# A change to a kernel

A Trainium2 kernel in raw Bass. Each change is traced through the code before it is run; then its result is given, and at the end why.

## The inputs

From the reference program:

~~~python
D_MODEL = 1024
BATCH = 1
SEQ = 1024
DEPTH = 2
CHUNK = 64
HEAD_DIM = 64
N_MIXERS = 2
SWA_Q_HEADS = 16
SWA_KV_HEADS = 4
SWA_WINDOW = 128
SWA_WIN_CHUNKS = SWA_WINDOW // CHUNK
FOX_HEADS = 16
FOX_QBLOCK = 128
D_FF = -(-8 * D_MODEL // (3 * 256)) * 256
ROPE_THETA = 10000.0
RMS_EPS = 1e-6
NEG_INF = -1e30
N_A_LAYERS = (DEPTH + 1) // 2
N_B_LAYERS = DEPTH // 2
kernel_name = "hybrid_swa_sink_fox_trunk"
_drawn_inputs = setup_inputs
def setup_inputs(seed: int = 0) -> dict:
    key = jax.random.key(seed)
    ks = jax.random.split(key, 16)
    f32 = jnp.float32
    D = D_MODEL
    swa_in_w = (SWA_Q_HEADS + 2 * SWA_KV_HEADS) * HEAD_DIM
    fox_in_w = 3 * FOX_HEADS * HEAD_DIM + FOX_HEADS
    x = jax.random.normal(ks[0], (BATCH, SEQ, D), f32)
    norm_mix = 1.0 + 0.05 * jax.random.normal(ks[1], (DEPTH, D), f32)
    norm_ffn = 1.0 + 0.05 * jax.random.normal(ks[2], (DEPTH, D), f32)
    swa_w_in = jax.random.normal(ks[3], (N_A_LAYERS, D, swa_in_w), f32) * D ** -0.5
    swa_sinks = jax.random.normal(ks[4], (N_A_LAYERS, SWA_Q_HEADS), f32)
    swa_w_out = jax.random.normal(ks[5], (N_A_LAYERS, SWA_Q_HEADS * HEAD_DIM, D), f32) * (SWA_Q_HEADS * HEAD_DIM) ** -0.5
    fox_w_in = jax.random.normal(ks[6], (N_B_LAYERS, D, fox_in_w), f32) * D ** -0.5
    fox_f_bias = (jnp.linspace(1.0, 6.0, FOX_HEADS, dtype=f32)[None, :]
                  + 0.1 * jax.random.normal(ks[7], (N_B_LAYERS, FOX_HEADS), f32))
    fox_w_out = jax.random.normal(ks[8], (N_B_LAYERS, FOX_HEADS * HEAD_DIM, D), f32) * (FOX_HEADS * HEAD_DIM) ** -0.5
    ffn_w_gate_up = jax.random.normal(ks[9], (DEPTH, D, 2 * D_FF), f32) * D ** -0.5
    ffn_w_down = jax.random.normal(ks[10], (DEPTH, D_FF, D), f32) * D_FF ** -0.5
    norm_final = 1.0 + 0.05 * jax.random.normal(ks[11], (D,), f32)
    return {"x": x, "norm_mix": norm_mix, "norm_ffn": norm_ffn,
            "swa_w_in": swa_w_in, "swa_sinks": swa_sinks, "swa_w_out": swa_w_out,
            "fox_w_in": fox_w_in, "fox_f_bias": fox_f_bias, "fox_w_out": fox_w_out,
            "ffn_w_gate_up": ffn_w_gate_up, "ffn_w_down": ffn_w_down,
            "norm_final": norm_final}
def setup_inputs(seed=0):
    import zlib
    import numpy as np
    out = dict(_drawn_inputs(seed))
    spreads = {}
    factors = {'swa_sinks': 8.0}
    for name, (base, spread) in spreads.items():
        noise = np.random.default_rng([zlib.crc32(name.encode()), seed]).standard_normal(out[name].shape)
        drawn = base * np.exp(spread * noise) if base else spread * noise
        out[name] = __import__('jax').numpy.asarray(drawn.astype(out[name].dtype))
    for name, factor in factors.items():
        out[name] = (out[name] * factor).astype(out[name].dtype)
    return out
~~~

## The kernel

This version passes the check below. Parts that the changes do not touch are left out, as marked.

~~~python
import numpy as np
from contextlib import ExitStack
import concourse.bass as bass
from concourse import mybir
FP32 = mybir.dt.float32
F32R = mybir.dt.float32r
BF16 = mybir.dt.bfloat16
ALU = mybir.AluOpType
ACT = mybir.ActivationFunctionType
AX = mybir.AxisListType
P = 128
SEQ = 1024
D = 1024
KD = D // P
TT = SEQ // P
HALF = SEQ // 2
HD = 64
CHUNK = 64
SWA_Q, SWA_KV = 16, 4
GQ = SWA_Q // SWA_KV
FOX_H = 16
# ... lines 22 to 24 left out
SWA_IN = (SWA_Q + 2 * SWA_KV) * HD // P
FOX_IN = 3 * FOX_H * HD // P
EPS = 1e-6
SCALE = HD ** -0.5
BIG = 1e30
def trunk(nc, x, norm_mix, norm_ffn, swa_w_in, swa_sinks, swa_w_out, fox_w_in, fox_f_bias, fox_w_out,
          w_gate_up, w_down, norm_final, rope, masks, out):
    ctx = ExitStack()
    with ctx:
        base = (nc.sbuf_base + 63) // 64 * 64
        def at(name, kib, shape, dt=FP32):
            return nc.alloc_sbuf_tensor_at(name, shape, dt, offset=base + int(kib * 1024))
        x_t = at("x_t", 0, [P, KD, SEQ])
# ... lines 38 to 41 left out
        h_hi = at("h_hi", 32, [P, KD, SEQ], F32R)
        h_lo = at("h_lo", 64, [P, KD, SEQ], F32R)
# ... lines 44 to 50 left out
        fox_first = [at("fox_first_q_hi", 112, [P, SEQ], F32R), at("fox_first_q_lo", 116, [P, SEQ], F32R),
                     at("fox_first_k", 120, [P, SEQ], F32R), at("fox_first_v_hi", 124, [P, TT, P], F32R),
                     at("fox_first_v_lo", 156, [P, TT, P], F32R)]
        swa_q_hi = [at("swa_q_hi0", 16, [P, 2, SEQ], F32R), at("swa_q_hi1", 64, [P, 2, SEQ], F32R)]
        swa_q_lo = [at("swa_q_lo0", 24, [P, 2, SEQ], F32R), at("swa_q_lo1", 72, [P, 2, SEQ], F32R)]
        swa_k_hi = [at("swa_k_hi0", 192, [P, SEQ], F32R), at("swa_k_hi1", 80, [P, SEQ], F32R)]
        swa_k_lo = [at("swa_k_lo0", 196, [P, SEQ], F32R), at("swa_k_lo1", 84, [P, SEQ], F32R)]
        o_hi = at("o_hi", 96, [P, KD, SEQ], F32R)
        o_lo = at("o_lo", 128, [P, KD, SEQ], F32R)
        hid_hi = at("hid_hi", 96, [P, 8, SEQ], F32R)
        hid_lo = at("hid_lo", 128, [P, 8, SEQ], F32R)
# ... lines 62 to 69 stand in the diff
        w_hi = [at(f"w_hi{i}", 168 + 4 * i, [P, KD, P], F32R) for i in range(2)]
        w_lo = [at(f"w_lo{i}", 176 + 4 * i, [P, KD, P], F32R) for i in range(2)]
        rstd = at("rstd", 184, [P, SEQ])
        ssq = at("ssq", 188, [P, SEQ])
# ... lines 74 to 79 stand in the diff
        small_at = [204 * 1024]
        def small(name, shape, dt=FP32):
# ... lines 82 to 86 left out
        ident = small("ident", [P, P])
# ... lines 88 to 90 left out
        ones = small("ones", [P, P])
        gains = small("gains", [P, 5, KD])
# ... lines 93 to 102 left out
        part_hi = [at(f"part_hi{i}", 136 + 4 * i, [P, SEQ], F32R) for i in range(2)]
        part_lo = [at(f"part_lo{i}", 144 + 4 * i, [P, SEQ], F32R) for i in range(2)]
# ... lines 105 to 108 left out
        psum = nc.alloc_psum_tensor("psum", [P, 8 * HALF], FP32)
        bank = [psum[:, i * HALF:(i + 1) * HALF] for i in range(8)]
        x_scr = nc.dram_tensor("x_scr", [P, KD, SEQ], FP32).ap()
        swa_qk = [nc.dram_tensor(f"swa_qk_{w}", [(SWA_Q + SWA_KV) * HD, SEQ], FP32).ap() for w in ("hi", "lo")]
        swa_v = [nc.dram_tensor(f"swa_v_{w}", [SWA_KV // 2, P, TT, P], FP32).ap() for w in ("hi", "lo")]
        fox_qk = [nc.dram_tensor(f"fox_qk_{w}", [2 * FOX_H * HD, SEQ], FP32).ap() for w in ("hi", "lo")]
        fox_v = [nc.dram_tensor(f"fox_v_{w}", [FOX_H // 2, P, TT, P], FP32).ap() for w in ("hi", "lo")]
        cum_scr = nc.dram_tensor("cum_scr", [FOX_H, SEQ], FP32).ap()
        def sem(name):
            return ctx.enter_context(nc.semaphore(name))
        w_loaded = [sem(f"w_loaded{i}") for i in range(2)]
        w_high = sem("w_high")
# ... lines 121 to 132 stand in the diff
        h_ready = sem("h_ready")
        hi_done = sem("hi_done")
        sq_done = sem("sq_done")
        sq_used = sem("sq_used")
        nat_done = sem("nat_done")
# ... lines 138 to 145 left out
        c_ready = sem("c_ready")
        part_high = sem("part_high")
        part_low = sem("part_low")
        value_high = sem("value_high")
        part_t = sem("part_t")
        stored = [sem(f"stored{i}") for i in range(2)]
# ... lines 152 to 161 left out
        x_stored = sem("x_stored")
# ... lines 163 to 173 left out
        def wait(eng, s, value):
            if not (isinstance(value, int) and value <= 0):
                eng.wait_ge(s, value)
# ... lines 177 to 187 left out
        class Attention:
            def __init__(self, name):
# ... lines 190 to 207 left out
                self.tiles = [(0, 1), (2, 3), (4,), (5,), (6,), (7,)] if self.fox else [(t,) for t in range(TT)]
# ... lines 209 to 215 stand in the diff
                self.unit_fills = sum(self.fills)
                self.groups = TT // 2 if self.fox else TT
# ... lines 218 to 237 left out
        O_BANK = 6
# ... lines 239 to 245 stand in the diff
                return 2 * pi + i // a.steps, i // a.steps, i % a.steps
            return None if last else (2 * pi + 2, 0, i - 2 * a.steps)
        def a_done(a, pi, i, first):
# ... lines 249 to 254 left out
        def rows(e):
            return slice(e * HD, (e + 1) * HD)
# ... lines 257 to 260 left out
        def fox_pieces(blocks, tb, p):
            at0, found = 0, []
# ... lines 263 to 271 left out
        w_in_view = {"swa": swa_w_in[0].rearrange("(k p) n -> p k n", p=P),
# ... lines 273 to 277 left out
        x_view = x[0].rearrange("(t p) d -> t p d", p=P)
        out_view = out[0].rearrange("(t p) d -> t p d", p=P)
        @block.sync
        def _(sp):
            def load_w(c, p, src, n=KD):
                wait(sp, w_split, c - 1)
                sp.dma_start(w_raw[p][:, 0:n, :], src).then_inc(w_loaded[p], 16)
            def strip(view, m):
                return view[:, :, bass.ds(m * P, P)]
# ... lines 287 to 289 left out
            def load_qk(a, u, e):
                hi, lo = a.qk
                wait(sp, a.qk_done, a.steps * (u - 1))
                if a.fox:
                    q_hi, q_lo, k = fox_operands(u, e)[:3]
                    for r in range(2):
                        sp.dma_start(q_hi[rows(r), :].bitcast(FP32), hi[bass.ds(u * HD, HD), :]).then_inc(a.qk_in[e], 16)
                        sp.dma_start(k[rows(r), :].bitcast(FP32), a.qk[r][bass.ds((FOX_H + u) * HD, HD), :])\
                            .then_inc(a.qk_in[e], 16)
                    sp.dma_start(q_lo[rows(0), :].bitcast(FP32), lo[bass.ds(u * HD, HD), :]).then_inc(a.qk_in[e], 16)
# ... lines 300 to 311 stand in the diff
                if a.fox:
                    for src, dst in zip(a.v, fox_operands(u, e)[3:]):
                        sp.dma_start(dst[:, :, :].bitcast(FP32),
                                     src[bass.ds(pi, 1)].rearrange("a p t d -> (a p) t d"))\
# ... lines 316 to 324 left out
            def load_ffn(layer, c0):
                for cg, cd, t0, n in ff_phases(c0):
# ... lines 327 to 329 left out
                    with sp.Fori(0, KD // 2) as i:
                        for p in range(2):
                            load_w(cd + 2 * i + p, p,
                                   dn_view[layer][:, t0:t0 + n, bass.ds((2 * i + p) * P, P)], n)
            def attention_loads(a):
                if a.fox:
                    sp.wait_ge(gate_stored, 16)
# ... lines 337 to 346 stand in the diff
                if not a.fox:
# ... lines 348 to 356 left out
                sp.wait_ge(a.pv_done, a.groups * a.units)
# ... lines 358 to 377 stand in the diff
                load_out_w(C_O0, w_out_view["swa"], i)
            load_ffn(0, C_F0)
            load_w(C_A1, 0, strip(w_in_view["fox"], 0))
# ... lines 381 to 383 left out
            sp.dma_start(wf_raw[:, :, :], w_in_view["fox"][:, :, f0:f0 + FOX_H]).then_inc(gate_in, 16)
            sp.dma_start(f_bias[:, :], fox_f_bias.rearrange("a h -> h a"), allow_slow_non_contiguous=True).then_inc(gate_in, 16)
# ... lines 386 to 393 left out
            for p in range(2):
# ... lines 395 to 401 stand in the diff
                pool.wait_ge(a.inv_done, n + 1)
# ... lines 403 to 408 left out
                else:
                    sc = score[sl][:, :].rearrange("p (g w) -> p g w", g=GQ)
                    nc.gpsimd.tensor_tensor(sc, sc, inv_l[sl][:, :].unsqueeze(2).to_broadcast([P, GQ, 2 * P]),
                                            ALU.mult).then_inc(a.norm_done, 1)
# ... lines 413 to 424 left out
            def sum_squares(c0, k):
                def pair(i, first):
                    for p in range(2):
                        for h in range(2):
                            n = 16 * k + 4 * i + 2 * p + h
                            pool.wait_ge(sq_done, n + 1)
                            wait(pool, sq_used, n)
                            if first and p == 0:
                                nc.gpsimd.tensor_copy(ssq[:, half(h)], sq[h][:, :]).then_inc(sq_used, 1)
                            else:
                                nc.gpsimd.tensor_tensor(ssq[:, half(h)], ssq[:, half(h)], sq[h][:, :], ALU.add)\
                                    .then_inc(sq_used, 1)
                pair(0, True)
                with pool.Fori(1, KD // 2) as i:
                    pair(i, False)
            def rope_cosine(c):
# ... lines 441 to 446 stand in the diff
                rope_cosine(c)
            attention(swa)
# ... lines 449 to 454 left out
        def _(act):
            def high(c, p):
                act.wait_ge(w_loaded[p], 8 * (c - p) + 16)
# ... lines 458 to 482 stand in the diff
                        .then_inc(stored[p], 16)
            def exps(a, u, e, s):
# ... lines 485 to 500 left out
            def probs_high(a, u, e, s):
                g = a.group(s)
                par = g % 2
                wait(act, a.pv_done, a.groups * u + g - 1)
                for j, blocks in enumerate(a.blocks[s]):
# ... lines 506 to 512 left out
                    else:
                        nc.scalar.activation(swa_p_hi[par][:, j, :], tb, ACT.Copy).then_inc(a.ph_done, 1)
# ... lines 515 to 546 left out
            def update(c0, k, store=False, final=False):
                def pair(i, ahead=True):
                    for p in range(2):
                        c = c0 + 2 * i + p
                        m = 2 * i + p
                        for h in range(2):
# ... lines 553 to 555 left out
                            xs = x_t[:, bass.ds(m, 1), half(h)]
                            dst = (x_fin if final else h_hi)[:, bass.ds(m, 1), half(h)]
# ... lines 558 to 574 left out
            def ffn(layer, c0, k):
                for gi, (cg, cd, t0, n) in enumerate(ff_phases(c0)):
                    def pair(j):
                        tile = FT * layer + t0 + j
                        for h in range(2):
                            act.wait_ge(evac_done, 2 * (cg + 2 * j) + h + 1)
# ... lines 581 to 583 left out
                        for h in range(2):
                            act.wait_ge(prod_done, 2 * tile + h + 1)
                            apart(act)
                            nc.scalar.activation(hid_hi[:, bass.ds(j, 1), half(h)], work_b[:, half(h)].unsqueeze(1),
                                                 ACT.Copy).then_inc(hid_hi_done, 1)
# ... lines 589 to 595 left out
                    else:
                        with act.Fori(0, n) as j:
                            pair(j)
                    if gi < len(FF_GROUPS) - 1:
# ... lines 600 to 605 stand in the diff
            act.dma_start(gains[:, 2:3, :], norm_mix[1:2].rearrange("a (k p) -> p a k", p=P), allow_slow_non_contiguous=True).then_inc(const_in, 16)
# ... lines 607 to 641 stand in the diff
            ffn(0, C_F0, 1)
            update(ff_phases(C_F0)[-1][1], 1, store=True)
            norm_root(2)
# ... lines 645 to 657 stand in the diff
            nc.scalar.activation(gate[5][:, :], gate[4][:, :], ACT.Ln).then_inc(gate_a, 1)
            with act.Fori(1, 4) as i:
                fox_in_pair(i, -1.0)
            act.wait_ge(gate_v, GATE_STEPS)
# ... lines 662 to 672 stand in the diff
            ffn(1, C_F1, 3)
            update(ff_phases(C_F1)[-1][1], 3, final=True)
# ... lines 675 to 679 left out
        def _(dve):
            V = nc.vector
            def low(c, p):
                dve.wait_ge(w_high, c + 1)
                V.tensor_tensor(w_lo[p][:, :, :], w_raw[p][:, :, :], w_hi[p][:, :, :].bitcast(FP32), ALU.subtract)\
                    .then_inc(w_split, 1)
# ... lines 686 to 698 left out
            def norm_diag(k):
                norm_factor(k)
                V.tensor_tensor(diag[:, :, :], ident[:, :].unsqueeze(1).to_broadcast([P, TT, P]),
                                nat_y[:, :].unsqueeze(2).to_broadcast([P, TT, P]), ALU.mult).then_inc(diag_done, 1)
# ... lines 703 to 720 left out
            def scores(a, u, e, s):
# ... lines 722 to 740 left out
                for g in range(GQ):
                    at0 = g % 2 * HALF + g // 2 * 2 * P
                    V.tensor_tensor_reduce(out=score[sl][:, g * 2 * P + w0:(g + 1) * 2 * P],
                                           in0=ps[:, at0 + w0:at0 + 2 * P],
                                           in1=band[:, :, :].rearrange("p a b -> p (a b)")[:, w0:2 * P],
                                           scale=SCALE, scalar=sinks[:, GQ * u + g:GQ * u + g + 1],
# ... lines 747 to 751 left out
            def inverse(a, u, e, s):
                n = a.count(u, s)
                sl = a.ring(e, s)
                dve.wait_ge(a.exp_done, n + 1)
                if a.fox:
                    m = len(a.tiles[s])
                    V.reciprocal(inv_l[sl][:, 0:m], psum_l[sl][:, 0:m]).then_inc(a.inv_done, 1)
                else:
                    V.tensor_tensor(psum_l[sl][:, :], psum_l[sl][:, :], sink_e[sl][:, :], ALU.add)\
                        .then_inc(a.sum_done, 1)
                    dve.wait_ge(a.sum_done, n + 1)
                    V.reciprocal(inv_l[sl][:, :], psum_l[sl][:, :]).then_inc(a.inv_done, 1)
            def probs_low(a, u, e, s):
                par = a.group(s) % 2
                for j, blocks in enumerate(a.blocks[s]):
# ... lines 767 to 774 left out
                    else:
                        V.tensor_tensor(swa_p_lo[par][:, j, :], tb, swa_p_hi[par][:, j, :].bitcast(FP32),
                                        ALU.subtract).then_inc(a.t_free, 1)
            def result_low(a, u, e, s, pi):
# ... lines 779 to 781 left out
                if a.fox:
                    at0 = (rows(e), bass.ds(pi, 1), slice(2 * P * g, 2 * P * (g + 1)))
                    V.tensor_tensor(o_lo[at0], pb[rows(e), 0:2 * P].unsqueeze(1), o_hi[at0].bitcast(FP32),
                                    ALU.subtract).then_inc(a.o_free, 1)
                else:
                    for r in range(2):
                        at0 = (rows(r), slice(2 * u, 2 * u + 2), slice(s * P, (s + 1) * P))
                        last = V.tensor_tensor(o_lo[at0],
                                               pb.rearrange("p (a b q) -> p a b q", a=2, b=2)[rows(r), :, r, :],
                                               o_hi[at0].bitcast(FP32), ALU.subtract)
                    last.then_inc(a.o_free, 1)
# ... lines 793 to 802 stand in the diff
                if last:
# ... lines 804 to 815 left out
            def update(c0, k, back=None, ahead_last=True, final=False, plain=False):
                def pair(i, ahead=True, back_sem=None):
                    if back_sem is not None:
                        dve.wait_ge(back_sem, 16)
                    for p in range(2):
                        c = c0 + 2 * i + p
                        m = 2 * i + p
                        for h in range(2):
                            dve.wait_ge(mm_done, 2 * c + h + 1)
                            xs = x_t[:, bass.ds(m, 1), half(h)]
                            V.tensor_tensor(xs, bank[2 * p + h].unsqueeze(1), xs, ALU.add).then_inc(evac_done, 1)
                        if not (plain or final):
                            for h in range(2):
                                n = 16 * k + 4 * i + 2 * p + h
                                dve.wait_ge(hi_done, n + 1)
                                xs = x_t[:, bass.ds(m, 1), half(h)]
# ... lines 832 to 847 left out
            def ffn(layer, c0, k):
                for gi, (cg, cd, t0, n) in enumerate(ff_phases(c0)):
                    def pair(j):
# ... lines 851 to 861 left out
                        for h in range(2):
                            dve.wait_ge(silu_done, 2 * tile + h + 1)
                            dve.wait_ge(evac_done, 2 * (c + 1) + h + 1)
# ... lines 865 to 878 left out
                    else:
                        with dve.Fori(0, n) as j:
                            pair(j)
# ... lines 882 to 905 stand in the diff
                if not first:
                    dve.wait_ge(c_ready, c)
                scale_half(c, 0, work_a, bank[2 * p])
# ... lines 909 to 912 left out
                dve.wait_ge(evac_done, 2 * c + 2)
# ... lines 914 to 919 left out
                V.tensor_tensor(work_b[:, :], work_b[:, :], rope_sin[:, :], ALU.mult).then_inc(sin_done, 1)
                dve.wait_ge(sin_done, c + 1)
                dve.wait_ge(cos_done, c + 1)
                if not first:
                    dve.wait_ge(part_low, c)
                V.tensor_tensor(work_c[:, :], rope_part[:, :], work_b[:, :], ALU.add).then_inc(c_ready, 1)
# ... lines 926 to 932 left out
            dve.wait_ge(c_ready, SWA_IN - 2)
# ... lines 934 to 993 left out
            for t in range(TT):
# ... lines 995 to 997 left out
                V.tensor_scalar(out_tile[t % 2][:, :], psum[:, t % 2 * D:(t % 2 + 1) * D], nat_y[:, t:t + 1], None,
                                ALU.mult).then_inc(out_ready, 1)
        @block.tensor
        def _(pe):
            T = nc.tensor
            def chunk(c, p, n, mh, ml, ready=None, after=None):
                pe.wait_ge(w_split, c + 1)
                for h in range(2):
                    wait(pe, evac_done, 2 * c + h - 3)
                    for k in range(n):
# ... lines 1008 to 1011 left out
                        last = T.matmul(bank[2 * p + h], w_lo[p][:, k, :], mh[:, k, half(h)], start=False,
                                        stop=k == n - 1)
                    last.then_inc(mm_done, 1)
# ... lines 1015 to 1025 stand in the diff
            def norm_bc(k):
                pe.wait_ge(diag_done, k_diag(k) + 1)
                for h in range(2):
                    T.matmul(bank[6 + h], ones[:, :], diag[:, 4 * h:4 * h + 4, :], start=True, stop=True)\
                        .then_inc(bc_done, 1)
            def k_diag(k):
# ... lines 1032 to 1038 stand in the diff
                        norm_bc(norm)
                chunk(c0, 0, n, mh, ml, ready, after0)
                chunk(c0 + 1, 1, n, mh, ml, None, after1)
            def values_t(c, before):
                pe.wait_ge(evac_done, 2 * c + 2)
                for h in range(2):
                    pe.wait_ge(part_low, before)
# ... lines 1046 to 1067 left out
            def h_wait(base):
                def ready(h, k):
                    pe.wait_ge(h_ready, base + 2 * k + h + 1)
                return ready
            def qk(a, u, e, s):
                n = a.count(u, s)
                at0 = s % 2 * SEQ
# ... lines 1075 to 1118 left out
            def pv(a, u, e, s, pi):
# ... lines 1120 to 1123 left out
                wait(pe, a.o_free, a.groups * u + g)
# ... lines 1125 to 1138 left out
            def pair_pe(a, pi, first, last):
                for i in range(2 * a.steps):
                    u, e, s = a_step(a, pi, i, last)
                    transposes(a, u, e, s)
                    if ahead := a_step(a, pi, i + a.ahead["qk"], last):
                        qk(a, *ahead)
                    if done := a_done(a, pi, i, first):
                        pv(a, *done)
# ... lines 1147 to 1152 stand in the diff
                    qk(a, 0, 0, s)
# ... lines 1154 to 1162 left out
            def ffn(layer, c0, h_base, k):
                for gi, (cg, cd, t0, n) in enumerate(ff_phases(c0)):
                    if gi == 0:
                        linear(cg, n, KD, h_hi, h_lo, h_wait(h_base), norm=k)
                        linear_rest(cg, n, KD, h_hi, h_lo)
                    else:
                        linear_rest(cg, n, KD, h_hi, h_lo, first=0)
                    def hid_wait(h, kk, t0=t0):
# ... lines 1171 to 1189 stand in the diff
            attention(swa)
            out_projection(swa, C_O0)
            ffn(0, C_F0, TT, 1)
            linear(C_A1, FOX_IN // 2, KD, h_hi, h_lo, h_wait(TT + 2 * KD), norm=2)
            pe.wait_ge(gate_w, 2)
            for h in range(2):
                for k in range(KD):
                    dst = bank[4 + h][0:FOX_H, :]
# ... lines 1198 to 1208 left out
            pe.wait_ge(evac_done, 2 * C_END)
            for t in range(TT):
                if t >= 2:
                    pe.wait_ge(out_ready, t - 1)
                for k in range(KD):
                    at0 = t % 2 * D + k * P
# ... lines 1215 to 1218 left out
def _constants():
# ... lines 1220 to 1228 left out
    masks = np.concatenate([np.eye(P), previous, own, causal], axis=1).astype(np.float32)
    return rope, masks
def kernel(**inputs):
# ... lines 1232 to 1234 left out
    rope, masks = _constants()
# ... lines 1236 to 1249 left out
~~~

## The check

Each version is built for the chip and then run in the instruction-level simulator with its race detector on. The run must end, and the outputs must be finite and agree with the reference within bounds. A version can fail by a data race, a semaphore race, a deadlock, NaN or inf, wrong values, a read of memory that it has not written, or a refusal by the build. The simulator fills memory that was never written with NaN and refuses most reads of bytes that still belong to an earlier tile.

## Change 1, to the kernel above

~~~diff
--- before.py
+++ after.py
@@ -62,8 +62,8 @@
         rope_cos = at("rope_cos", 96, [P, SEQ])
         rope_sin = at("rope_sin", 100, [P, SEQ])
         rope_part = at("rope_part", 116, [P, SEQ])
-        start_sq = at("start_sq", 104, [P, KD, P])
-        start_x = [at(f"start_x{i}", 108 + 4 * i, [P, D]) for i in range(2)]
+        start_sq = [at(f"start_sq{i}", 104 + 12 * i, [P, KD, P]) for i in range(2)]
+        start_x = [at(f"start_x{i}", (108, 112, 120, 124)[i], [P, D]) for i in range(4)]
         gate = [at(f"gate{i}", 96 + 4 * i, [FOX_H, SEQ]) for i in range(8)]
         out_tile = [at(f"out_tile{i}", 96 + 4 * i, [P, D]) for i in range(2)]
         w_raw = [at(f"w_raw{i}", 160 + 4 * i, [P, KD, P]) for i in range(2)]
@@ -74,6 +74,7 @@
         work_a = at("work_a", 192, [P, SEQ])
         work_b = at("work_b", 196, [P, SEQ])
         work_c = at("work_c", 200, [P, SEQ])
+        start_h = [at(f"start_h{i}", 196 + 4 * i, [P, KD, P]) for i in range(2)]
         diag = at("diag", 196, [P, TT, P])
         sq = [at(f"sq{i}", 192 + 2 * i, [P, HALF]) for i in range(2)]
         cum_all = [at(f"cum_all{i}", 192 + 4 * i, [P, SEQ]) for i in range(2)]
@@ -121,12 +122,16 @@
         w_split = sem("w_split")
         mm_done = sem("mm_done")
         evac_done = sem("evac_done")
+        ident_in = sem("ident_in")
+        gain_in = sem("gain_in")
+        ones_ready = sem("ones_ready")
         const_in = sem("const_in")
         rope_in = sem("rope_in")
         const_ready = sem("const_ready")
-        xin_loaded = [sem(f"xin_loaded{i}") for i in range(2)]
+        xin_loaded = [sem(f"xin_loaded{i}") for i in range(4)]
         xin_t = sem("xin_t")
         start_copy = sem("start_copy")
+        start_square = sem("start_square")
         start_gain = sem("start_gain")
         start_hi = sem("start_hi")
         start_sum = sem("start_sum")
@@ -209,7 +214,7 @@
                 self.steps = len(self.tiles)
                 self.rings = 6 if self.fox else 4
                 self.ahead = dict(qk=4, scores=4, exps=3, inverse=3, norm=3) if self.fox else \
-                    dict(qk=3, scores=3, exps=2, inverse=2, norm=2)
+                    dict(qk=3, scores=3, exps=2, inverse=1, norm=1)
                 self.blocks = [[[(0, 0, 1), (1, 0, 2)]], [[(2, 0, 3)], [(3, 0, 4)]]] + \
                     [[[(t, 0, 4)], [(t, 4, t - 3)]] for t in range(4, TT)] if self.fox else [[0, 1]] * TT
                 self.fills = [len(b) for b in self.blocks]
@@ -239,7 +244,7 @@
         swa, fox = Attention("swa"), Attention("fox")
         cum_in = [sem(f"fox_cum_in{e}") for e in range(2)]
         swa_row = sem("swa_row")
-        N_CONST = 9
+        N_CONST = 7
         GATE_STEPS = 14
         def a_step(a, pi, i, last):
             if i < 2 * a.steps:
@@ -300,12 +305,17 @@
                     wait(sp, a.max_done, a.steps * (u - 1))
                     sp.dma_start(cum_all[e][:, :], cum_scr[bass.ds(u, 1), :].to_broadcast([P, SEQ])).then_inc(cum_in[e], 16)
                     return
-                for src, q_dst, k_dst in ((hi, swa_q_hi, swa_k_hi), (lo, swa_q_lo, swa_k_lo)):
-                    sp.dma_start(q_dst[e][:, :, :].bitcast(FP32),
+                load_q(a, u, e)
+                load_k(a, u, e)
+            def load_q(a, u, e):
+                for src, dst in zip(a.qk, (swa_q_hi, swa_q_lo)):
+                    sp.dma_start(dst[e][:, :, :].bitcast(FP32),
                                  src[2 * u * P:(2 * u + 2) * P, :].rearrange("(a p) n -> p a n", p=P))\
                         .then_inc(a.qk_in[e], 16)
+            def load_k(a, u, e):
+                for src, dst in zip(a.qk, (swa_k_hi, swa_k_lo)):
                     for r in range(2):
-                        sp.dma_start(k_dst[e][rows(r), :].bitcast(FP32),
+                        sp.dma_start(dst[e][rows(r), :].bitcast(FP32),
                                      src[(SWA_Q + u) * HD:(SWA_Q + u + 1) * HD, :]).then_inc(a.qk_in[e], 16)
             def load_v(a, u, e, pi):
                 wait(sp, a.pv_done, a.groups * (u - 1))
@@ -337,10 +347,8 @@
                     sp.wait_ge(stored[0], 16 * SWA_IN + 32 * (FOX_H + 2) // 2)
                     load_unit(a, 0, 0, 0)
                 else:
-                    for p in range(2):
-                        sp.wait_ge(stored[p], 16 * (SWA_IN - 2))
-                    sp.wait_ge(x_stored, 16)
-                    load_qk(a, 0, 0)
+                    sp.wait_ge(stored[0], 16 * (SWA_Q // 2 + 2))
+                    load_k(a, 0, 0)
                 sp.wait_ge(mm_done, 2 * (C_O1 if a.fox else C_O0))
                 for p in range(2):
                     sp.wait_ge(stored[p], 16 * (SWA_IN + (FOX_IN if a.fox else 0)))
@@ -358,20 +366,24 @@
                 k = 2 if a.fox else 0
                 sp.dma_start(x_t[:, 0:2, :], x_scr[:, 0:2, :]).then_inc(x_back[k], 16)
                 sp.dma_start(x_t[:, 2:KD, :], x_scr[:, 2:KD, :]).then_inc(x_back[k + 1], 16)
-            sp.dma_start(ident[:, :], masks[:, 0:P]).then_inc(const_in, 16)
-            sp.dma_start(start_x[0][:, :], x_view[0]).then_inc(xin_loaded[0], 16)
-            sp.dma_start(gains[:, 0:1, :], norm_mix[0:1].rearrange("a (k p) -> p a k", p=P), allow_slow_non_contiguous=True).then_inc(const_in, 16)
-            sp.dma_start(start_x[1][:, :], x_view[1]).then_inc(xin_loaded[1], 16)
-            load_w(0, 0, strip(w_in_view["swa"], 0))
-            load_w(1, 1, strip(w_in_view["swa"], 1))
-            for t in range(2, TT):
-                sp.wait_ge(xin_t, t - 1)
-                sp.dma_start(start_x[t % 2][:, :], x_view[t]).then_inc(xin_loaded[t % 2], 16)
+            sp.dma_start(ident[:, :], masks[:, 0:P]).then_inc(ident_in, 16)
+            for t in range(TT):
+                if t >= 4:
+                    sp.wait_ge(xin_t, t - 3)
+                sp.dma_start(start_x[t % 4][:, :], x_view[t]).then_inc(xin_loaded[t % 4], 16)
+                if t == 4:
+                    load_w(0, 0, strip(w_in_view["swa"], 0))
+                if t == 6:
+                    load_w(1, 1, strip(w_in_view["swa"], 1))
             sp.dma_start(rope_cos[:, :], rope[0]).then_inc(rope_in, 16)
             sp.dma_start(rope_sin[:, :], rope[1]).then_inc(rope_in, 16)
             with sp.Fori(1, SWA_IN // 2) as i:
                 for p in range(2):
                     load_w(2 * i + p, p, strip(w_in_view["swa"], 2 * i + p))
+            sp.wait_ge(x_stored, 16)
+            for p in range(2):
+                sp.wait_ge(stored[p], 32)
+            load_q(swa, 0, 0)
             load_out_w(C_O0, w_out_view["swa"], 0)
             attention_loads(swa)
             with sp.Fori(1, KD // 2) as i:
@@ -395,7 +407,7 @@
                 sp.wait_ge(out_stored[p], 16 * TT // 2)
         @block.gpsimd
         def _(pool):
-            nc.gpsimd.memset(ones[:, :], 1.0).then_inc(const_ready, 1)
+            nc.gpsimd.memset(ones[:, :], 1.0).then_inc(ones_ready, 1)
             def norm_probs(a, u, e, s):
                 n = a.count(u, s)
                 sl = a.ring(e, s)
@@ -441,6 +453,11 @@
                 pool.wait_ge(evac_done, 2 * c + 2)
                 wait(pool, c_ready, c)
                 nc.gpsimd.tensor_tensor(rope_part[:, :], work_a[:, :], rope_cos[:, :], ALU.mult).then_inc(cos_done, 1)
+            for t in range(TT):
+                pool.wait_ge(start_copy, t + 1)
+                wait(pool, start_sum, t - 1)
+                xs = x_t[:, :, t * P:(t + 1) * P]
+                nc.gpsimd.tensor_tensor(start_sq[t % 2][:, :, :], xs, xs, ALU.mult).then_inc(start_square, 1)
             pool.wait_ge(rope_in, 32)
             rope_cosine(0)
             with pool.Fori(1, SWA_IN - 2) as c:
@@ -458,25 +475,30 @@
                 wait(act, mm_done, 2 * c - 2)
                 nc.scalar.activation(w_hi[p][:, :, :], w_raw[p][:, :, :], ACT.Copy).then_inc(w_high, 1)
             def norm_root(k):
-                act.wait_ge(nat_done, k + 1)
+                if k:
+                    act.wait_ge(nat_done, k)
+                else:
+                    act.wait_ge(start_sum, TT)
                 nc.scalar.activation(nat_y[:, :], bank[5][:, 0:TT], ACT.Sqrt, bias=eps_c[:, :], scale=1.0 / D)\
                     .then_inc(sd_done, 1)
             def norm_spread(k):
                 for h in range(2):
                     act.wait_ge(bc_done, 2 * k + h + 1)
                     nc.scalar.activation(rstd[:, half(h)], bank[6 + h], ACT.Copy).then_inc(rstd_ready, 1)
-            def part_high_out(m, p, before, scale, s, value, dst, row):
+            def part_high_of(p, before, scale, s, value):
                 act.wait_ge(s, value)
                 wait(act, stored[p], 16 * (before - p))
                 nc.scalar.activation(part_hi[p][:, :], work_c[:, :], ACT.Copy, scale=scale).then_inc(part_high, 1)
-                act.wait_ge(part_low, before + 1)
-                for t, d in ((part_hi, dst[0]), (part_lo, dst[1])):
-                    act.dma_start(d[bass.ds(row * P, P), :], t[p][:, :].bitcast(FP32)).then_inc(stored[p], 16)
-            def value_high_out(m, p, before, t_before, dst):
+            def value_high_of(p, before, t_before):
                 act.wait_ge(stored[p], 16 * (before - p))
                 for h in range(2):
                     act.wait_ge(part_t, 2 * t_before + h + 1)
                     nc.scalar.activation(part_hi[p][:, half(h)], bank[4 + h], ACT.Copy).then_inc(value_high, 1)
+            def store_part(p, before, dst, m):
+                act.wait_ge(part_low, before + 1)
+                for t, d in ((part_hi, dst[0]), (part_lo, dst[1])):
+                    act.dma_start(d[bass.ds(m * P, P), :], t[p][:, :].bitcast(FP32)).then_inc(stored[p], 16)
+            def store_value(p, before, dst, m):
                 act.wait_ge(part_low, before + 1)
                 for t, d in ((part_hi, dst[0]), (part_lo, dst[1])):
                     act.dma_start(d[bass.ds(m, 1)].rearrange("a p t d -> (a p) (t d)"), t[p][:, :].bitcast(FP32))\
@@ -600,6 +622,7 @@
                         with act.Fori(0, KD // 2) as i:
                             for p in range(2):
                                 high(cd + 2 * i + p + 2, p)
+            act.dma_start(gains[:, 0:1, :], norm_mix[0:1].rearrange("a (k p) -> p a k", p=P), allow_slow_non_contiguous=True).then_inc(gain_in, 16)
             act.dma_start(band[:, :, :], masks[:, P:3 * P].rearrange("p (a b) -> p a b", a=2)).then_inc(const_in, 16)
             act.dma_start(causal[:, :], masks[:, 3 * P:4 * P]).then_inc(const_in, 16)
             act.dma_start(gains[:, 1:2, :], norm_ffn[0:1].rearrange("a (k p) -> p a k", p=P), allow_slow_non_contiguous=True).then_inc(const_in, 16)
@@ -607,35 +630,41 @@
             act.dma_start(gains[:, 3:4, :], norm_ffn[1:2].rearrange("a (k p) -> p a k", p=P), allow_slow_non_contiguous=True).then_inc(const_in, 16)
             act.dma_start(gains[:, 4:5, :], norm_final.rearrange("(a k p) -> p a k", a=1, p=P), allow_slow_non_contiguous=True).then_inc(const_in, 16)
             act.dma_start(sinks[:, :], swa_sinks.to_broadcast([P, SWA_Q])).then_inc(const_in, 16)
+            def start_high(t):
+                act.wait_ge(start_gain, t + 1)
+                nc.scalar.activation(h_hi[:, :, t * P:(t + 1) * P], start_h[t % 2][:, :, :], ACT.Copy)\
+                    .then_inc(start_hi, 1)
             for t in range(TT):
                 ps = psum[:, t % 2 * D:(t % 2 + 1) * D].rearrange("p (k q) -> p k q", q=P)
                 act.wait_ge(xin_t, t + 1)
                 nc.scalar.activation(x_t[:, :, t * P:(t + 1) * P], ps, ACT.Copy).then_inc(start_copy, 1)
-                act.wait_ge(start_copy, 2 * t + 1)
-                wait(act, start_sum, t)
-                nc.scalar.activation(start_sq[:, :, :], x_t[:, :, t * P:(t + 1) * P], ACT.Square)\
-                    .then_inc(start_copy, 1)
-                act.wait_ge(start_gain, t + 1)
-                nc.scalar.activation(h_hi[:, :, t * P:(t + 1) * P],
-                                     work_c[:, :].rearrange("p (k q) -> p k q", q=P), ACT.Copy).then_inc(start_hi, 1)
+                if t > 0:
+                    start_high(t - 1)
             high(0, 0)
+            start_high(TT - 1)
             high(1, 1)
-            act.wait_ge(start_copy, 2 * TT)
+            act.wait_ge(start_copy, TT)
             act.dma_start(x_scr[:, :, :], x_t[:, :, :]).then_inc(x_stored, 16)
             norm_root(0)
             norm_spread(0)
-            def swa_rope_pair(i, scale):
+            def swa_rope_pair(i, scale, first=False):
                 for p in range(2):
                     c = 2 * i + p
                     high(c + 2, p)
-                    part_high_out(c, p, c, scale, c_ready, c + 1, swa_qk, c)
-            swa_rope_pair(0, -1.0)
+                    if not (first and p == 0):
+                        store_part(1 - p, c - 1, swa_qk, c - 1)
+                    part_high_of(p, c, scale, c_ready, c + 1)
+            swa_rope_pair(0, -1.0, True)
             with act.Fori(1, 4) as i:
                 swa_rope_pair(i, -1.0)
             swa_rope_pair(4, 1.0)
-            for p in range(2):
-                high(12 + p, p)
-                value_high_out(p, p, 10 + p, p, swa_v)
+            high(12, 0)
+            store_part(1, 9, swa_qk, 9)
+            value_high_of(0, 10, 0)
+            high(13, 1)
+            store_value(0, 10, swa_v, 0)
+            value_high_of(1, 11, 1)
+            store_value(1, 11, swa_v, 1)
             act.wait_ge(x_stored, 16)
             attention(swa)
             update(C_O0, 0)
@@ -645,13 +674,15 @@
             norm_spread(2)
             act.wait_ge(gate_in, 32)
             nc.scalar.activation(wf_hi[:, :, :], wf_raw[:, :, :], ACT.Copy).then_inc(gate_w, 1)
-            def fox_in_pair(i, scale):
+            def fox_in_pair(i, scale, first=False):
                 for p in range(2):
                     m = 2 * i + p
                     c = C_A1 + m
                     high(c + 2, p)
-                    part_high_out(m, p, SWA_IN + m, scale, evac_done, 2 * c + 2, fox_qk, m)
-            fox_in_pair(0, -1.0)
+                    if not (first and p == 0):
+                        store_part(1 - p, SWA_IN + m - 1, fox_qk, m - 1)
+                    part_high_of(p, SWA_IN + m, scale, evac_done, 2 * c + 2)
+            fox_in_pair(0, -1.0, True)
             act.wait_ge(gate_v, 4)
             nc.scalar.activation(gate[3][:, :], gate[2][:, :], ACT.Exp).then_inc(gate_a, 1)
             act.wait_ge(gate_v, 5)
@@ -662,11 +693,19 @@
             act.dma_start(cum_scr[:, :], gate[7][:, :]).then_inc(gate_stored, 16)
             with act.Fori(4, 8) as i:
                 fox_in_pair(i, 1.0)
-            with act.Fori(0, 4) as i:
+            def value_pair(i, first=False):
                 for p in range(2):
                     m = 2 * i + p
                     high(C_A1 + 16 + m + 2, p)
-                    value_high_out(m, p, SWA_IN + 16 + m, 2 + m, fox_v)
+                    if first and p == 0:
+                        store_part(1, SWA_IN + 15, fox_qk, 15)
+                    else:
+                        store_value(1 - p, SWA_IN + 16 + m - 1, fox_v, m - 1)
+                    value_high_of(p, SWA_IN + 16 + m, 2 + m)
+            value_pair(0, True)
+            with act.Fori(1, 4) as i:
+                value_pair(i)
+            store_value(1, SWA_IN + FOX_IN - 1, fox_v, FOX_H // 2 - 1)
             act.wait_ge(x_stored, 16 * (KD + 1))
             attention(fox)
             update(C_O1, 2)
@@ -793,10 +832,12 @@
             def pair_dve(a, pi, first, last):
                 for i in range(2 * a.steps):
                     u, e, s = a_step(a, pi, i, last)
+                    if not a.fox and (ahead := a_step(a, pi, i + a.ahead["inverse"], last)):
+                        inverse(a, *ahead)
                     probs_low(a, u, e, s)
                     if ahead := a_step(a, pi, i + a.ahead["scores"], last):
                         scores(a, *ahead)
-                    if ahead := a_step(a, pi, i + a.ahead["inverse"], last):
+                    if a.fox and (ahead := a_step(a, pi, i + a.ahead["inverse"], last)):
                         inverse(a, *ahead)
                     if done := a_done(a, pi, i, first):
                         result_low(a, *done)
@@ -882,24 +923,25 @@
                     if gi < len(FF_GROUPS) - 1:
                         update(cd, None, plain=True)
             V.memset(eps_c[:, :], EPS)
+            def start_low(t):
+                dve.wait_ge(start_hi, t + 1)
+                V.tensor_tensor(h_lo[:, :, t * P:(t + 1) * P], start_h[t % 2][:, :, :],
+                                h_hi[:, :, t * P:(t + 1) * P].bitcast(FP32), ALU.subtract).then_inc(h_ready, 1)
+            dve.wait_ge(gain_in, 16)
+            for t in range(TT):
+                dve.wait_ge(start_copy, t + 1)
+                wait(dve, h_ready, t - 1)
+                V.tensor_tensor(start_h[t % 2][:, :, :], x_t[:, :, t * P:(t + 1) * P],
+                                gains[:, 0, :].unsqueeze(2).to_broadcast([P, KD, P]), ALU.mult).then_inc(start_gain, 1)
+                if t > 0:
+                    start_low(t - 1)
+            low(0, 0)
+            start_low(TT - 1)
+            low(1, 1)
             dve.wait_ge(const_in, 16 * N_CONST)
             V.tensor_copy(ident_bf[:, :], ident[:, :]).then_inc(const_ready, 1)
             V.tensor_copy(causal_bf[:, :], causal[:, :]).then_inc(const_ready, 1)
             V.tensor_scalar(sinks[:, :], sinks[:, :], -1.0, None, ALU.mult).then_inc(const_ready, 1)
-            for t in range(TT):
-                wc = work_c[:, :].rearrange("p (k q) -> p k q", q=P)
-                dve.wait_ge(start_copy, 2 * t + 1)
-                wait(dve, h_ready, t)
-                V.tensor_tensor(wc, x_t[:, :, t * P:(t + 1) * P], gains[:, 0, :].unsqueeze(2).to_broadcast([P, KD, P]), ALU.mult)\
-                    .then_inc(start_gain, 1)
-                dve.wait_ge(start_copy, 2 * t + 2)
-                V.tensor_reduce(ssq[:, t * P:(t + 1) * P], start_sq[:, :, :].rearrange("p k q -> p q k"),
-                                AX.X, ALU.add).then_inc(start_sum, 1)
-                dve.wait_ge(start_hi, t + 1)
-                V.tensor_tensor(h_lo[:, :, t * P:(t + 1) * P], wc,
-                                h_hi[:, :, t * P:(t + 1) * P].bitcast(FP32), ALU.subtract).then_inc(h_ready, 1)
-            low(0, 0)
-            low(1, 1)
             norm_diag(0)
             dve.wait_ge(rstd_ready, 2)
             def swa_rope_strip(c, p, first=False, before=-1.0):
@@ -1015,11 +1057,7 @@
                     if after:
                         after(h)
             def norm_sums(k):
-                if k == 0:
-                    pe.wait_ge(start_sum, TT)
-                    pe.wait_ge(const_ready, 4)
-                else:
-                    pe.wait_ge(sq_used, 16 * k)
+                pe.wait_ge(sq_used, 16 * k)
                 for t in range(TT):
                     last = T.matmul(bank[5][:, t:t + 1], ssq[:, t * P:(t + 1) * P], ones[:, 0:1], start=True, stop=True)
                 last.then_inc(nat_done, 1)
@@ -1032,7 +1070,7 @@
                 return k
             def linear(c0, pairs, n, mh, ml, ready=None, norm=None):
                 def after0(h):
-                    if norm is not None and h == 0:
+                    if norm and h == 0:
                         norm_sums(norm)
                 def after1(h):
                     if norm is not None and h == 0:
@@ -1147,6 +1185,7 @@
                 if last:
                     pv(a, 2 * pi + 1, 1, a.steps - 1, pi)
             def attention(a):
+                pe.wait_ge(const_ready, 3)
                 pe.wait_ge(evac_done, 2 * (C_O1 if a.fox else C_O0))
                 pe.wait_ge(rstd_ready, 6 if a.fox else 2)
                 for s in range(a.ahead["qk"]):
@@ -1171,19 +1210,31 @@
                         pe.wait_ge(hid_ready, 2 * (FT * layer + t0 + kk) + h + 1)
                     linear(cd, KD // 2, n, hid_hi, hid_lo, hid_wait)
                     linear_rest(cd, KD // 2, n, hid_hi, hid_lo)
-            pe.wait_ge(const_in, 16 * N_CONST)
+            def start_sums(t):
+                pe.wait_ge(start_square, t + 1)
+                for k in range(KD):
+                    last = T.matmul(bank[5][:, t:t + 1], start_sq[t % 2][:, k, :], ones[:, 0:1], start=k == 0,
+                                    stop=k == KD - 1)
+                last.then_inc(start_sum, 1)
+            pe.wait_ge(ident_in, 16)
+            pe.wait_ge(ones_ready, 1)
             for t in range(TT):
-                pe.wait_ge(xin_loaded[t % 2], 16 * (t // 2 + 1))
+                pe.wait_ge(xin_loaded[t % 4], 16 * (t // 4 + 1))
                 if t >= 2:
-                    pe.wait_ge(start_copy, 2 * (t - 2) + 1)
+                    pe.wait_ge(start_copy, t - 1)
                 for k in range(KD):
                     at0 = t % 2 * D + k * P
-                    last = T.transpose(psum[:, at0:at0 + P], start_x[t % 2][:, k * P:(k + 1) * P], ident[:, :])
+                    last = T.transpose(psum[:, at0:at0 + P], start_x[t % 4][:, k * P:(k + 1) * P], ident[:, :])
                 last.then_inc(xin_t, 1)
-            pe.wait_ge(start_copy, 2 * TT - 1)
+                if t >= 2:
+                    start_sums(t - 2)
+            pe.wait_ge(start_copy, TT)
             def start_wait(h, k):
                 if k == 0:
                     pe.wait_ge(h_ready, 4 * h + 4)
+                    if h == 1:
+                        start_sums(TT - 2)
+                        start_sums(TT - 1)
             linear(C_A0, SWA_IN // 2, KD, h_hi, h_lo, start_wait, norm=0)
             linear_rest(C_A0, 5, KD, h_hi, h_lo)
             value_chunks(C_A0 + 10, 1, SWA_IN - 2)
~~~

### Trace

1. The hunks, in order.
   - `start_sq` becomes two 4 KiB buffers at 104 and 116 KiB. `start_x` becomes four, at 108, 112, 120 and 124.
   - `start_h` is added at 196 and 200.
   - Semaphores `ident_in`, `gain_in`, `ones_ready` and `start_square` are added. `xin_loaded` grows to four, and `N_CONST` goes 9 to 7.
   - SWA `inverse` and `norm` lead drops 2 to 1, with `inverse` moved ahead of `probs_low`.
   - `load_qk` for SWA splits into `load_q` and `load_k`. `load_q` is issued before `load_out_w`. `load_k` waits only on `stored[0]`.
   - The x loads and the first two weight loads are reordered.
   - Pool computes the start squares.
   - Act defers each `store_part`/`store_value` by one strip, except the last value store of each layer. `norm_root` waits change.
   - DVE start loop is pipelined by one tile. `start_sums` on the tensor engine uses bank 5. `const_ready` falls to three increments.

2. Constants: seven `const_in` DMAs remain on Act: band, causal, gains 1 to 4, sinks. `N_CONST` 7 matches. `const_ready` receives exactly three increments from DVE, matching `pe.wait_ge(const_ready, 3)`. `ident` is read by DVE without a direct wait, but DVE has passed `start_copy`, which follows `xin_t`, which follows `pe.wait_ge(ident_in, 16)`. That closes it.

3. Start loads: tile 4 reuses `start_x[0]` after `xin_t >= 1`, when transpose 0 is finished. Tile 7 reuses slot 3 after `xin_t >= 4`. The tensor engine waits 16 for tiles 0 to 3 and 32 for tiles 4 to 7. Each semaphore has one load in flight. Sound.

4. Squares: Pool at t=0 and t=1 waits for no sum. At t=2 it waits `start_sum >= 1`, so slot 0 is free. At t=7 it waits for 6, and `start_sums(5)` is issued in the tensor engine's t=7 trip. Tiles 6 and 7 are summed in `start_wait` at h=1, k=0. Could that cycle? Those squares need sums 5 and 6, while `h_ready` needs only Act and DVE. No cycle. Bank 5 holds one accumulation group at a time, so each `start=k == 0` clears only bits of finished columns. `norm_root(0)` waits `start_sum` 8 before reading bank 5.

5. `start_h`: DVE tile 2 waits `h_ready >= 1`, after `start_low(0)`, which itself followed `start_hi` 1. Tile 7 waits for 6. Act's `start_high(t-1)` waits `start_gain` t. At the end `high(0,0)` precedes `start_high(7)` and `low(0,0)` precedes `start_low(7)`. The order is the same on both engines, so no deadlock. `diag` at 196 is written after `start_low(7)`. `eps_c` precedes `start_gain`, which Act has waited for.

6. `start_sq1` shares 116 KiB with `rope_part`. Pool writes `rope_part` only after `evac_done >= 2`, and the printed `dve.wait_ge(rstd_ready, 2)` before the strips places that after the norm and all eight sums. Closed.

7. `load_q(swa,0,0)` writes 16 to 32 KiB, inside `x_t`. `x_stored >= 16` covers the DMA reader. `stored[p] >= 32` covers strips 0 and 1, rows 0 to 255, exactly the rows read. Those strips follow the norm, hence Pool's and DVE's reads of `x_t`. Sound.

8. `load_k(swa,0,0)` reads rows 1024 to 1087, in strip 8. Strip 8 has p=0 and is the fifth store there: 5 * 32 = 160 = `16 * (SWA_Q // 2 + 2)`. The source is ready.
   What about the destination? `swa_k_hi0` is 192 to 196 KiB, exactly `work_a`. `swa_k_lo0` is 196 to 200, exactly `work_b`. Strip 9 still uses both: `scale_half(c, 0, work_a, ...)`, Pool's `work_a * rope_cos`, DVE's `work_b * rope_sin`, and the add reading `work_b`.
   The old code waited for both `stored[p]` at 160. `stored[1] >= 160` included strip 9, whose store follows `c_ready` 10, hence every use of both buffers. The new code drops that wait.

9. Does `stored[0] >= 160` imply strip 9 is computed? In Act's c=9 trip the order is `high(11, 1)`, `store_part(0, 8, swa_qk, 8)`, then `part_high_of(1, 9, ..., c_ready, 10)`. The store waits `part_low >= 9`, concerning strip 8. DVE's strip 9 itself does `dve.wait_ge(part_low, c)` with c=9 just before its add into `work_c`. So `part_low` 9 always precedes that add. The store of strip 8 can complete while the add, and possibly Pool's `cos_done` 10 product, is unfinished. This wait does not protect the buffers.

10. Other waits on the sync queue: `x_stored` and `stored[p] >= 32` are early. `load_out_w(C_O0, ..., 0)` goes through `load_w`, whose wait is `w_split >= c - 1`. With C_O0 = 12 and both buffers loaded, that is 12, meaning `low(11, 1)` is finished. The position of `low(11, 1)` inside DVE's strip is in left-out lines. If it came after strip 9's add, it would close the hazard. If it came earlier, beside the scaling, it would not. `high(11, 1)` needs only `mm_done >= 20`, chunk 9's matmuls, so nothing printed holds it until the rope is finished. The printed edges do not order `load_k` behind strip 9.

11. Remaining places. Act's deferral: `part_high_of` for strip c waits `stored[p] >= 16 * (c - p)`, and that store was issued at trip c-1. Strip 9's store comes before `value_high_of(0, ...)`, and value 11 waits `stored[1] >= 160`, already issued. In the FoX branch `store_part(1, SWA_IN + 15, ...)` precedes the first value and the last value is stored after the loop. Store counts stay 32 per strip. No cycle appears.

12. SWA lead 1: at step i DVE runs `inverse(i+1)`, whose exponentials have lead 2 and were issued by Act a step earlier. Pool normalises i+1 one step ahead of `transposes(i+1)`. Four ring slots cover lead 3. The prologue lines are left out. The printed order gives no deadlock.

13. Ranking: the one fault is the DMA of the first K operands into `work_a` and `work_b` while strip 9's rope still reads or writes them, since its `stored[1]` guard was removed. The only possible rescue is the hidden place of `low(11, 1)`. The race detector would report the unordered accesses before wrong values matter. The forecast is a data race in SBUF.

Verdict before the run: it fails with a data race (chance of passing: 27 in 100).

### Result

The version failed with a data race.

~~~text
RaceCondition: Single-core race (core 0)
WRITE(swa_k_hi0_86) without proper synchronization with prior op READ(work_a_121) which is DVE instruction #123, but this WRITE is only synchronized with DVE instructions through #122. The current op is SDMA packets on HWDGE queue of SP (qSPDynamicHW) engines 0,1,2,3,4,5,6,7,8,9,10,11,12,13,14,15 (#27 on engine 0).
Prior Instruction I-4093 : DVE TensorCopy wait:S[evac_done]>=20 out=[dt.float32@work_b_122_set:[[1024, 32], [1, 1024]]] in=[dt.float32@work_a_121_set+32768:[[1024, 32], [1, 1024]]] 
Current Instruction I-228 :  SP DMACopy wait:S[stored0]>=160 out=[dt.float32@swa_k_hi0_86_set:[[1024, 64], [1, 1024]]] in=[dt.float32@swa_qk_hi_set+1048576:[[1024, 64], [1, 1024]]] queue=qSPDynamicHW mode=Copy oob_is_err=True cce_op=AluOpType.bypass single_packet=False ant_dge_precooked=False  update:S[swa_qk_in0]+=16
~~~

## Trying a fix

Steps 8 and 9 found this: I-228, waiting only for `stored0` >= 160, overwrites `work_a` before DVE #123, strip 9's copy under `evac_done` >= 20, is ordered; its order ends at #122. Restoring `stored[1]` >= 160 covers `work_a` and `work_b`, keeping the early `load_q`.

~~~diff
--- before.py
+++ after.py
@@ -349,4 +349,5 @@
                 else:
                     sp.wait_ge(stored[0], 16 * (SWA_Q // 2 + 2))
+                    sp.wait_ge(stored[1], 16 * (SWA_Q // 2 + 2))
                     load_k(a, 0, 0)
                 sp.wait_ge(mm_done, 2 * (C_O1 if a.fox else C_O0))
~~~

Strips 1, 3, 5, 7 and 9 give `stored[1]` exactly 160. Strip 9's store follows `c_ready` 10, hence the copy, Pool's product and the final add. The store now follows `high(12, 0)`, whose weights `load_out_w` likely issues before this wait, so no cycle is visible. The remaining risk is a second fault in the pipelined start or the shorter `inverse` lead that this race hid. Chance of passing: 77 in 100.

The patched version passed the check.

The pass confirms the added wait and the absence of a deadlock in the simulator; it was not run on a chip. The patch cures the overlap. It gives up K's early load: `load_k` again waits for both `stored` counts, as before the change, and so for strip 9's two store DMAs, which end later than the add that sets `c_ready` to 10. That `load_out_w` issues `high(12, 0)`'s weights first was a guess at left-out lines. By the printed lines a wait for `c_ready >= 10` beside the one on `stored[0]` would also cover strip 9's uses of both buffers, with less ordering; it was not run.

## Why change 1 failed

What orders a load has to cover the compute engines' earlier uses of its destination as well as its source. The rule comes from the code's offsets and the message; before the change, `stored[1]` in the removed loop protected both buffers.

A chip is exposed too: the Trainium skill's page "Trainium Architecture — The Big Picture" says that engines run in parallel and synchronize only through semaphores, so K data could replace `work_a` before strip 9 reads it. Not run.

The trace in hindsight. The forecast was right. Steps 8 and 9 decided it.

Step 4 is false in "`h_ready` needs only Act and DVE": `start_low(7)` stands behind `low(0, 0)`, hence `high(0, 0)` and SP's weight load, and `start_copy` needs the transposes. The load needs only `xin_t >= 1`, so no cycle follows.

Step 10 is false in "`high(11, 1)` needs only `mm_done >= 20`": it also waits `w_loaded[1] >= 96`.

Step 10's doubt rested on left-out lines, `load_out_w` and the place of `low(11, 1)`. The message settles it: SP's waits end before strip 9's copy. Step 12 rested partly on a left-out prologue; the patched version's pass supports it for the simulator.

To carry over. When a prefetch's wait is narrowed to the store that makes its source ready, check separately that the remaining waits cover the earlier reads and writes, on every engine, of whatever shares the destination's addresses.
